# A change to a kernel

A Trainium2 kernel in Tile for eight cores. Each change is traced through the code before it is run; then its result is given, and at the end why.

## The inputs

From the reference program:

~~~python
D_MODEL = 2048
BATCH = 1
SEQ = 256
DEPTH = 1
CHUNK = 64
Q_BLOCK = 128
MEM_LEN = 256
EPS = 1e-6
CONV_WIDTH = 1024
SHORT_CONV_K = 3
DIFF_HEADS = 8
DIFF_QK_DIM = 64
DIFF_V_DIM = 2 * DIFF_QK_DIM
DIFF_QK_WIDTH = DIFF_HEADS * 2 * DIFF_QK_DIM
DIFF_WIDTH = DIFF_HEADS * DIFF_V_DIM
CROSS_HEADS = 4
CROSS_HEAD_DIM = 256
CROSS_WIDTH = CROSS_HEADS * CROSS_HEAD_DIM
N_BRANCH = 3
D_FF = 5632
FFN_CONV_K = 3
IN_SPLITS = (CONV_WIDTH, CONV_WIDTH, CONV_WIDTH, DIFF_QK_WIDTH, DIFF_QK_WIDTH, DIFF_WIDTH, CROSS_WIDTH)
IN_WIDTH = sum(IN_SPLITS)
IN_OFFSETS = tuple(int(o) for o in np.cumsum(IN_SPLITS)[:-1])
kernel_name = "hybrid_gated_conv_diffattn_memxattn_block"
_drawn_inputs = setup_float32
def setup_float32(seed: int = 0) -> dict:
    key = jax.random.key(0)
    ks = jax.random.split(key, 26)
    def nrm(k, shape, scale):
        return jax.random.normal(k, shape, jnp.float32) * scale
    def gain(k, shape):
        return 1.0 + 0.05 * jax.random.normal(k, shape, jnp.float32)
    L, D = DEPTH, D_MODEL
    return {
        "x": nrm(ks[0], (BATCH, SEQ, D), 1.0),
        "mem": nrm(ks[1], (BATCH, MEM_LEN, D), 1.0),
        "g_mix_pre": gain(ks[2], (L, D)),
        "w_in": nrm(ks[3], (L, D, IN_WIDTH), D ** -0.5),
        "w_gate": nrm(ks[4], (L, D, N_BRANCH * D), D ** -0.5),
        "b_gate": nrm(ks[5], (L, N_BRANCH * D), 0.02),
        "conv_w": nrm(ks[6], (L, SHORT_CONV_K, CONV_WIDTH), SHORT_CONV_K ** -0.5),
        "w_conv_out": nrm(ks[7], (L, CONV_WIDTH, D), CONV_WIDTH ** -0.5),
        "lambda_q1": nrm(ks[8], (L, DIFF_QK_DIM), 0.1),
        "lambda_k1": nrm(ks[9], (L, DIFF_QK_DIM), 0.1),
        "lambda_q2": nrm(ks[10], (L, DIFF_QK_DIM), 0.1),
        "lambda_k2": nrm(ks[11], (L, DIFF_QK_DIM), 0.1),
        "g_diff_sub": gain(ks[12], (L, DIFF_V_DIM)),
        "w_diff_out": nrm(ks[13], (L, DIFF_WIDTH, D), DIFF_WIDTH ** -0.5),
        "g_mem": gain(ks[14], (L, D)),
        "w_mem_kv": nrm(ks[15], (L, D, 2 * CROSS_WIDTH), D ** -0.5),
        "w_cross_out": nrm(ks[16], (L, CROSS_WIDTH, D), CROSS_WIDTH ** -0.5),
        "w_o": nrm(ks[17], (L, D, D), D ** -0.5),
        "g_mix_post": gain(ks[18], (L, D)),
        "g_ffn_pre": gain(ks[19], (L, D)),
        "w_up": nrm(ks[20], (L, D, 2 * D_FF), D ** -0.5),
        "ffn_conv_w": nrm(ks[21], (L, FFN_CONV_K, 2 * D_FF), FFN_CONV_K ** -0.5),
        "w_down": nrm(ks[22], (L, D_FF, D), D_FF ** -0.5),
        "g_ffn_post": gain(ks[23], (L, D)),
    }
def setup_float32(seed=0):
    import zlib
    import numpy as np
    out = dict(_drawn_inputs(seed))
    spreads = {}
    factors = {'b_gate': 8.0, 'lambda_k1': 8.0, 'lambda_q2': 8.0, 'g_mem': 8.0}
    for name, (base, spread) in spreads.items():
        noise = np.random.default_rng([zlib.crc32(name.encode()), seed]).standard_normal(out[name].shape)
        drawn = base * np.exp(spread * noise) if base else spread * noise
        out[name] = __import__('jax').numpy.asarray(drawn.astype(out[name].dtype))
    for name, factor in factors.items():
        out[name] = (out[name] * factor).astype(out[name].dtype)
    return out
def setup_inputs():
    return {k: jnp.asarray(v).astype(jnp.bfloat16) for k, v in setup_float32(0).items()}
~~~

## The kernel

This version passes the check below.

~~~python
from contextlib import ExitStack
from concourse import bass, mybir
from concourse.libnrt import PhysicalAddress, get_dma_mask_from_physical, logical_to_physical_core_id
from concourse.masks import make_identity
BF = mybir.dt.bfloat16
F32 = mybir.dt.float32
ACT = mybir.ActivationFunctionType
ALU = mybir.AluOpType
AX = mybir.AxisListType
GROUPS = [list(range(8))]
EPS = 1e-6
def input_shard_spec():
    ax = ("core_a", "core_b", "hbm")
    return {
        "x": (None, None, ax),
        "mem": (None, None, ax),
        "g_mem": (None, ax),
        "conv_w": (None, None, ax),
        "w_conv_out": (None, None, ax),
        "w_diff_out": (None, None, ax),
        "w_cross_out": (None, None, ax),
        "w_o": (None, None, ax),
        "w_down": (None, None, ax),
        "g_ffn_post": (None, ax),
        "g_mix_post": (None, ax),
    }
def kernel(tc, ins, outs):
    nc = tc.nc
    V, S, G, T, SY = nc.vector, nc.scalar, nc.gpsimd, nc.tensor, nc.sync
    es = ExitStack()
    es.enter_context(tc.manual_schedule(engines={mybir.EngineType.PE, mybir.EngineType.DVE, mybir.EngineType.Activation, mybir.EngineType.Pool}))
    P = es.enter_context(tc.tile_pool(name="persist", bufs=1))
    PS = es.enter_context(tc.tile_pool(name="ps", bufs=8, space=bass.MemoryType.PSUM))
    def psum(dtype=F32):
        n = 512 if dtype == F32 else 1024
        return PS.tile([128, n], dtype, tag="ps", name="ps")
    def tt(out, a, b, op, eng=None):
        return (eng or V).tensor_tensor(out=out, in0=a, in1=b, op=op)
    def ts(out, a, s1, s2, op0, op1=None):
        if op1 is None:
            return V.tensor_scalar(out=out, in0=a, scalar1=s1, scalar2=None, op0=op0)
        return V.tensor_scalar(out=out, in0=a, scalar1=s1, scalar2=s2, op0=op0, op1=op1)
    def stt(out, a, s, b, op0, op1):
        return V.scalar_tensor_tensor(out=out, in0=a, scalar=s, in1=b, op0=op0, op1=op1)
    def act(out, a, f, **kw):
        return S.activation(out=out, in_=a, func=f, **kw)
    pid = SY.partition_id()
    pair_col = pid * 128 + (pid % 2) * 896
    GX = P.tile([128, 40, 256], BF, name="GX")
    Gt = GX[:, 0:24, :].rearrange("p (b r) f -> p b r f", b=3)
    Mt = GX[:, 24:40, :].rearrange("p (r h) (j f) -> p r h j f", h=2, j=2)
    G01 = GX[:, 0:32, :].rearrange("p (g h r) (c f) -> p g h r c f", g=2, h=2, c=2)
    G2 = GX[:, 32:40, :].rearrange("p a b -> p (a b)").rearrange("p (h r f) -> p h r f", h=2, r=8)
    def ga(b, r, h):
        return G2[:, h, r, :] if b == 2 else G01[:, b // 3, h, r, b % 3, :]
    Zt = P.tile([128, 8, 2, 2, 128], BF, name="Zt")
    Sx = P.tile([128, 2, 256], F32, name="Sx")
    STG = P.tile([128, 2, 8, 1], F32, name="STG")
    STB = P.tile([128, 2, 8, 2], F32, name="STB")
    STX = P.tile([128, 2, 8, 2], F32, name="STX")
    msx = P.tile([128, 2], F32, name="msx")
    WO3 = P.tile([128, 24, 256], BF, name="wout")
    w_out = [WO3[:, i * 8:i * 8 + 8, :] for i in range(3)]
    X2 = WO3[:, 0:16, :].rearrange("p (r t) f -> p r t f", t=2)
    w_o = P.tile([128, 16, 256], BF, name="wo")
    Ft = w_o.rearrange("p (r t) f -> p r t f", t=2)
    SSx = P.tile([128, 2, 8, 2], F32, name="SSx")
    GH = P.tile([128, 4, 256], BF, name="GH")
    w_up = [P.tile([128, 8, 1408], BF, name="wup0"), None]
    xg2 = P.tile([128, 16, 256], BF, name="xg2")
    PT = P.tile([128, 128], F32, name="PT")
    PRa = P.tile([18, 128], BF, name="PRa")
    PRm = P.tile([16, 128], BF, name="PRm")
    PRb = P.tile([64, 128], BF, name="PRb")
    idb = P.tile([128, 128], BF, name="idb")
    idf = P.tile([128, 128], F32, name="idf")
    onesf = P.tile([128, 128], F32, name="onesf")
    onesb = P.tile([128, 128], BF, name="onesb")
    rbc = P.tile([128, 256], F32, name="rbc")
    rA = P.tile([128, 2, 128], BF, name="rA")
    r2 = P.tile([128, 2, 128], F32, name="r2")
    rT = P.tile([128, 2], F32, name="rT")
    half = P.tile([128, 8], F32, name="halfc")
    xoT = P.tile([128, 2, 256], BF, name="xoT")
    gpost = P.tile([128, 256], BF, name="gpost")
    gates = P.tile([128, 6, 256], BF, name="gates")
    mT = P.tile([128, 2, 2, 128], BF, name="mT")
    zb = P.tile([128, 2, 2, 128], BF, name="zb")
    qz = P.tile([128, 2, 256], BF, name="qz")
    kT = P.tile([128, 256], BF, name="kT")
    XV = P.tile([128, 256], BF, name="XV")
    xq = P.tile([128, 256], BF, name="xq")
    kc = P.tile([128, 256], BF, name="kc")
    XM = P.tile([128, 256], BF, name="XM")
    ccn = P.tile([128, 256], BF, name="ccn")
    cvn = P.tile([128, 256], BF, name="cvn")
    GW = P.tile([128, 48, 256], BF, name="GW")
    w_g = [GW[:, i * 16:i * 16 + 16, :] for i in range(3)]
    w_dn = GW[:, 0:40, :].rearrange("p (b c) n -> p b c n", b=5)
    w_dh = GW[:, 40:44, :]
    xg = P.tile([128, 16, 256], BF, name="xg")
    h2 = xg.rearrange("p a f -> p (a f)").rearrange("p (h k f) -> p h k f", h=2, k=16)
    ot = xg.rearrange("p a f -> p (a f)").rearrange("p (t d) -> p t d", t=2)
    ecm = tc.tile_pool(name="early", bufs=1)
    E = ecm.__enter__()
    xo = E.tile([128, 2, 256], BF, name="xo")
    memo = E.tile([128, 2, 256], BF, name="memo")
    lam4 = E.tile([1, 4, 64], BF, name="lam4")
    w_pr = [E.tile([128, 16, 256], BF, name=f"wpr{i}") for i in range(3)]
    w_cb = E.tile([128, 16, 128], BF, name="wcb")
    R = [E.tile([128, 2, 256], BF, name=f"rp{i}") for i in range(4)]
    w_pr.append(E.tile([128, 16, 256], BF, name="wpr3"))
    moT = E.tile([128, 2, 256], BF, name="moT")
    memT = GX[:, 24:40, :]
    inflight = []
    params = []
    win = [6.0]
    SYNC = mybir.DependencyInfo(mybir.DependencyClass.Sync, mybir.DependencyReason.DATA)
    def wload(out, in_, cost):
        ins_ = SY.dma_start(out=out, in_=in_)
        tot = cost
        for prev, c in reversed(inflight):
            if tot + c > win[0]:
                tc.add_manual_dep(ins_.ins, prev, SYNC, reason="bounded prefetch")
                break
            tot += c
        inflight.append((ins_.ins.name, cost))
        if params:
            params.pop(0)()
    def load_row(eng, dst, n):
        eng.dma_start(out=dst, in_=ins[n][0].rearrange("(a b) -> a b", b=128))
    def load_pair(i, part=range(4)):
        src_, off = ((ins["w_in"], 3072), (ins["w_in"], 5120), (ins["w_mem_kv"], 0), (ins["w_in"], 1024))[i]
        src = src_[0].rearrange("(k p) c -> p k c", p=128)[:, :, bass.ds(pair_col + off, 256)]
        for q in part:
            ks = slice(q * 4, q * 4 + 4) if i else slice(q % 2 * 8 + q // 2, q % 2 * 8 + 8, 2)
            wload(w_pr[i][:, ks], src[:, ks], 0.79)
    def load_cb():
        src = ins["w_in"][0].rearrange("(k p) c -> p k c", p=128)[:, :, bass.ds(pid * 128, 128)]
        for q in range(4):
            wload(w_cb[:, q * 4:q * 4 + 4], src[:, q * 4:q * 4 + 4], 0.73)
    def load_gate(i):
        src = ins["w_gate"][0].rearrange("(k p) c -> p k c", p=128)[:, :, bass.ds(pid * 256 + i * 2048, 256)]
        for q in range(4):
            wload(w_g[i][:, q * 4:q * 4 + 4], src[:, q * 4:q * 4 + 4], 0.79)
    R_MIX, R_MEM, R_FFN, R_BG, R_CW, R_SUB, R_GO, R_FG, R_FV, R_FH, R_GF = 0, 16, 32, 64, 70, 73, 74, 76, 91, 106, 109
    S.dma_start(out=xo[:], in_=ins["x"][0].rearrange("(t p) d -> p t d", p=128))
    load_row(S, PRa[0:16], "g_mix_pre")
    S.dma_start(out=PRa[16:18], in_=ins["g_mem"][0].rearrange("(a b) -> a b", b=128))
    make_identity(nc, idb[:])
    V.memset(PRb[:], 0.0)
    V.memset(onesf[:], 1.0)
    make_identity(nc, idf[:])
    G.memset(half[:], -0.5)
    V.memset(onesb[:], 1.0)
    V.memset(qz[64:128, 0, :], 0.0)
    V.memset(qz[0:64, 1, :], 0.0)
    B0 = 64
    fcw = ins["ffn_conv_w"][0].rearrange("t (h c) -> t h c", h=2)
    def prow(r, n, src):
        SY.dma_start(out=PRb[r - B0:r - B0 + n, :], in_=src)
    def fold(src):
        return src.rearrange("(a b) -> a b", b=128)
    load_pair(0, (0, 1, 2))
    win[0] = 3.3
    c1cm = tc.collective(replica_groups=GROUPS, sems=80, shared_outs=[X2, Ft, SSx[:], GH[:], STX[:], xg2[:], GX[:], Zt[:], Sx[:], STG[:], STB[:], qz[:], kT[:], XV[:], xq[:], kc[:], XM[:], ccn[:], cvn[:]])
    c1 = c1cm.__enter__()
    sent = {}
    def send(cc, sem, pieces, to=range(8)):
        n_eng = 16 // len(to)
        for arm in tc.SwitchCoreId([mybir.EngineType.Pool], n=256):
            me = arm.logical % 8
            base = arm.logical - me
            phys = [logical_to_physical_core_id(base + r, arm.node_id_4 & 1, trn_type="TRN2") for r in range(8)]
            taken, tr = 0, []
            reach = {d: get_dma_mask_from_physical(phys[me], phys[d]) for d in (me ^ t for t in to)}
            for d in sorted(reach, key=lambda d: bin(reach[d]).count("1")):
                free = reach[d] & ~taken
                mask = sum(1 << e for e in [e for e in range(16) if free >> e & 1][:n_eng])
                taken |= mask
                pa = PhysicalAddress.from_phys(phys[d])
                mine = [(src, bass.Dst(dst, rid=pa.rid, pnc=pa.pnc, write_sem=cc.sems[sem].sem)) for src, dst in pieces(me, d)]
                if len(mine) == 1:
                    tr.append(bass.RemoteDMATransfer(dma_engine_mask=mask, srcs=[mine[0][0]], dsts=[mine[0][1]], alu_op=0))
                else:
                    tr.append(bass.RemoteDMATransfer(dma_engine_mask=mask, pieces=[([bass.Src(s_)], [d_]) for s_, d_ in mine], alu_op=0))
            local = cc.sems[len(cc.sems) // 2 + sem]
            cc.remote_dma_fused(tr, local_sem=local)
        sent.setdefault((id(cc), sem), []).append([src for d in range(2) for src, _ in pieces(d, d ^ to[0])])
        return 16
    def finish(cc, sems):
        for sem in sems:
            parts = sent[id(cc), sem]
            cc.wait_inc(cc.sems[len(cc.sems) // 2 + sem], 16 * len(parts), acquire_for_writing=sum(parts, []), block_collective=True)
    def allgather(cc, dst, src, sem, acq):
        inc = send(cc, sem, lambda me, d: [(src, dst(me))])
        cc.wait_inc(cc.sems[sem], inc, acquire=[acq])
    def col(r):
        return PT[:, r:r + 1]
    own = E.tile([128, 2, 2], F32, name="own")
    def own_stats(i, src, dve):
        for t in range(2):
            junk = E.tile([128, 256], BF, tag=f"junk{i}", name="junk")
            if dve:
                V.scalar_tensor_tensor(out=junk[:], in0=src[:, t], scalar=1.0, in1=src[:, t], op0=ALU.mult, op1=ALU.mult, accum_out=own[:, i, t:t + 1])
            else:
                act(junk[:], src[:, t], ACT.Square, accum_out=own[:, i, t:t + 1])
    def own_T(src):
        p = psum(BF)
        for j in range(2):
            for t in range(2):
                T.transpose(p[:, j * 256 + t * 128:j * 256 + t * 128 + 128], src[:, t, j * 128:(j + 1) * 128], idb[:])
        return p
    def norm_stat(rc, ms, i):
        sq = E.tile([128, 2], F32, tag="sq", bufs=2, name="sq")
        V.tensor_reduce(out=sq[:], in_=STX[:, i].rearrange("p r t -> p t r"), axis=AX.X, op=ALU.add)
        ts(ms, sq[:], 1.0 / 2048, EPS, ALU.mult, ALU.add)
        tt(rc, ms, half[:, 0:2], ALU.pow, eng=G)
    def bcast(dst, c, n):
        dg = E.tile([128, 2, 128], F32, tag="diag", name="diag")
        for t in range(2):
            ts(dg[:, t, :], idf[:], c[:, t:t + 1], None, ALU.mult)
        p = psum()
        for t in range(2):
            T.matmul(p[:, t * 128:(t + 1) * 128], lhsT=onesf[:], rhs=dg[:, t, :], start=True, stop=True)
        act(dst, p[:, 0:256], ACT.Copy)
    EO = [k for j in range(2) for k in range(j, 16, 2)]
    def proj(w, src, p, cols=slice(0, 128)):
        for k in range(16):
            T.matmul(p, lhsT=w[:, k, cols], rhs=src[:, k, :], start=(k == 0), stop=(k == 15))
    def spin(n):
        w = psum()
        for _ in range(n):
            T.matmul(w[:, 0:128], lhsT=idb[:], rhs=idb[:], start=True, stop=True)
    S.preload_act_table(ACT.Exp)
    spin(24)
    px = [psum(BF) for _ in range(2)]
    for j in range(2):
        for t in range(2):
            T.transpose(px[j][:, t * 128:t * 128 + 128], xo[:, t, j * 128:(j + 1) * 128], idb[:])
    own_stats(0, xo, False)
    V.tensor_copy(out=xoT[:, 0], in_=px[0][:, 0:256])
    inc = send(c1, 16, lambda me, d: [(xoT[:, 0], xg2[:, 2 * me])])
    c1.wait_inc(c1.sems[16], inc, acquire=[xg2[:, 0:16:2]])
    mark = V.tensor_copy(out=xoT[:, 1], in_=px[1][:, 0:256])
    inc = send(c1, 9, lambda me, d: [(xoT[:, 1, 0:128], xg2[:, 2 * me + 1, 0:128])])
    c1.wait_inc(c1.sems[9], inc, acquire=[xg2[:, 1:16:2, 0:128]])
    inc = send(c1, 39, lambda me, d: [(xoT[:, 1, 128:256], xg2[:, 2 * me + 1, 128:256]), (own[:, 0], STX[:, 0, me])])
    c1.wait_inc(c1.sems[39], inc, acquire=[xg2[:, 1:16:2, 128:256], STX[:, 0]])
    inflight.clear()
    inflight.append((mark.ins.name, 9.0))
    wload(memo[:], ins["mem"][0].rearrange("(t p) d -> p t d", p=128), 0.36)
    load_pair(0, (3,))
    load_row(SY, PRm[0:16], "g_ffn_pre")
    for i, n in enumerate(("lambda_q1", "lambda_k1", "lambda_q2", "lambda_k2")):
        G.dma_start(out=lam4[:, i, :], in_=ins[n][:, :])
    G.dma_start(out=PRb[R_SUB - B0:R_SUB - B0 + 1, :], in_=ins["g_diff_sub"][:, :])
    G.dma_start(out=PRb[R_CW - B0:R_CW - B0 + 3, :], in_=ins["conv_w"][0])
    G.dma_start(out=PRb[R_GO - B0:R_GO - B0 + 2, :], in_=fold(ins["g_mix_post"][0]))
    params += [lambda i=i: prow(R_BG + 2 * i, 2, fold(ins["b_gate"][0][bass.ds(pid * 256 + i * 2048, 256)])) for i in range(3)]
    params.append(lambda: prow(R_GF, 2, fold(ins["g_ffn_pre"][0][bass.ds(pid * 256, 256)])))
    for r, h in ((R_FG, 0), (R_FV, 1)):
        for t in range(3):
            params.append(lambda r=r, h=h, t=t: prow(r + 5 * t, 5, fold(fcw[t, h, bass.ds(pid * 704, 640)])))
    for h in range(2):
        params.append(lambda h=h: SY.dma_start(out=PRb[R_FH - B0:R_FH - B0 + 3, h * 64:h * 64 + 64], in_=fcw[:, h, bass.ds(pid * 704 + 640, 64)]))
    load_pair(1)
    load_pair(2)
    load_pair(3)
    load_cb()
    load_gate(1)
    load_gate(2)
    load_gate(0)
    for i, n in ((1, "w_diff_out"), (2, "w_cross_out"), (0, "w_conv_out")):
        src = ins[n][0].rearrange("(k p) c -> p k c", p=128)
        for q in range(2):
            wload(w_out[i][:, q * 4:q * 4 + 4], src[:, q * 4:q * 4 + 4], 0.79)
    wov = ins["w_o"][0].rearrange("(k p) c -> p k c", p=128)
    for q in range(4):
        wload(w_o[:, q * 4:q * 4 + 4], wov[:, q * 4:q * 4 + 4], 0.79)
    upv = ins["w_up"][0].rearrange("(k p) c -> p k c", p=128)
    def load_up_a():
        for k in range(0, 16, 2):
            for lo, off in ((0, 0), (768, 5632)):
                wload(w_up[k // 8][:, k % 8:k % 8 + 2, lo:lo + 384], upv[:, k:k + 2, bass.ds(pid * 704 + off, 384)], 0.59)
    def load_up_b():
        for k in range(0, 16, 2):
            for lo, n, off, c in ((384, 320, 384, 0.5), (1152, 256, 5632 + 384, 0.4)):
                wload(w_up[k // 8][:, k % 8:k % 8 + 2, lo:lo + n], upv[:, k:k + 2, bass.ds(pid * 704 + off, n)], c)
            if k % 4 == 2:
                wload(w_up[k // 8][:, k % 8 - 2:k % 8 + 2, 704:768], upv[:, k - 2:k + 2, bass.ds(pid * 704 + 5632 + 640, 64)], 0.37)
    ptp = psum(BF)
    T.transpose(ptp[:, 0:18], PRa[:], idb[0:18, 0:18])
    V.tensor_copy(out=PT[:, 0:18], in_=ptp[:, 0:18])
    spin(40)
    def scale_x(j, tok):
        for i, k in enumerate(range(j, 16, 2)):
            if i % 3 < 2:
                ts(xg[:, k, tok], xg2[:, k, tok], col(R_MIX + k), None, ALU.mult)
            else:
                act(xg[:, k, tok], xg2[:, k, tok], ACT.Copy, scale=col(R_MIX + k))
    scale_x(0, slice(0, 256))
    pp = psum()
    def pair0(ks, tok, cs=range(2)):
        for c in cs:
            for k in ks:
                T.matmul(pp[:, c * 256 + tok.start:c * 256 + tok.stop], lhsT=w_pr[0][:, k, c * 128:c * 128 + 128], rhs=xg[:, k, tok],
                         start=(k == 0 and c == 0), stop=(k == 15), skip_group_check=True)
    pair0(EO[:8], slice(0, 256), (0,))
    px = own_T(memo)
    pair0(EO[:8], slice(0, 256), (1,))
    own_stats(1, memo, False)
    scale_x(1, slice(0, 128))
    pair0(EO[8:], slice(0, 128))
    for j in range(2):
        ts(moT[:, j], px[:, j * 256:(j + 1) * 256], col(R_MEM + j), None, ALU.mult)
    norm_stat(rT[:], msx[:], 0)
    inc = send(c1, 15, lambda me, d: [(moT.rearrange("p a b -> p (a b)"), memT[:, 2 * me:2 * me + 2].rearrange("p a b -> p (a b)")), (own[:, 1], STX[:, 1, me])])
    c1.wait_inc(c1.sems[15], inc, acquire=[memT, STX[:, 1]])
    scale_x(1, slice(128, 256))
    pair0(EO[8:], slice(128, 256))
    rM = E.tile([128, 2], F32, name="rM")
    msm = E.tile([128, 2], F32, name="msm")
    rmb = E.tile([128, 256], F32, name="rmb")
    lp = E.tile([1, 2, 64], F32, name="lp")
    ls = E.tile([1, 2], F32, name="ls")
    le = E.tile([1, 4], F32, name="le")
    nlam = E.tile([128, 1], F32, name="nlam")
    vv = E.tile([128, 2, 128], BF, name="vv")
    pd = E.tile([128, 2, 2, 256], BF, name="pd")
    G.memset(pd[:], 0.0)
    def pair_mm(i, src):
        ps2 = psum()
        for c in range(2):
            proj(w_pr[i], src, ps2[:, c * 256:(c + 1) * 256], slice(c * 128, c * 128 + 128))
        return ps2
    def pair_send(i, ps2, rb, dsts, acq):
        tt(R[i][:], ps2[:].rearrange("p (c f) -> p c f", c=2), rb[:].unsqueeze(1).broadcast_to([128, 2, 256]), ALU.mult)
        inc = send(c1, 10 + i, lambda me, d: dsts(me % 2, R[i][:, d % 2]), to=[0, 1])
        c1.wait_inc(c1.sems[10 + i], inc, acquire=acq)
    bcast(rbc[:], rT, "r")
    ptp = psum(BF)
    T.transpose(ptp[:, 0:16], PRm[:], idb[0:16, 0:16])
    pair_send(0, pp, rbc, lambda kind, r: [(r[0:64], qz[0:64, 0]), (r[64:128], qz[64:128, 1])] if kind == 0 else [(r, kT[:])], [qz[:], kT[:]])
    V.tensor_copy(out=PT[:, 32:48], in_=ptp[:, 0:16])
    for i in range(2):
        tt(lp[:, i, :], lam4[:, 2 * i, :], lam4[:, 2 * i + 1, :], ALU.mult)
    V.tensor_reduce(out=ls[:], in_=lp[:], axis=AX.X, op=ALU.add)
    act(le[:, 0:2], ls[:], ACT.Exp)
    tt(le[:, 2:3], le[:, 1:2], le[:, 0:1], ALU.subtract)
    ts(le[:, 2:3], le[:, 2:3], -0.2, None, ALU.add)
    hb = P.tile([128, 6], F32, name="hb")
    ggo = P.tile([128, 2], F32, name="ggo")
    go5 = P.tile([128, 2], F32, name="go5")
    HS = [slice(0, 128), slice(128, 256)]
    gps = {}
    def gate_mm(b, h, p=None, js=range(2)):
        p = gps[b, h] = gps.get((b, h)) or (psum() if p is None else p)
        for j in js:
            for k in range(16):
                T.matmul(p[:, j * 128:(j + 1) * 128], lhsT=w_g[b][:, k, j * 128:(j + 1) * 128], rhs=xg[:, k, HS[h]],
                         start=(k == 0), stop=(k == 15))
    def gate_ev(b, h):
        gt = P.tile([128, 2, 128], F32, tag="gt", bufs=2, name="gth")
        tt(gt[:], gps[b, h][:, 0:256].rearrange("p (j f) -> p j f", j=2), rbc[:, HS[h]].unsqueeze(1).broadcast_to([128, 2, 128]), ALU.mult)
        for j in range(2):
            act(gates[:, b * 2 + j, HS[h]], gt[:, j], ACT.Tanh, scale=0.5, bias=hb[:, b * 2 + j:b * 2 + j + 1])
    def gate_half(b, h):
        gate_mm(b, h)
        gate_ev(b, h)
    pp = pair_mm(1, xg)
    pair_send(1, pp, rbc, lambda kind, r: [(r, XV[:] if kind == 0 else xq[:])], [XV[:], xq[:]])
    pl = psum()
    T.matmul(pl[:, 0:1], lhsT=onesf[0:1, :], rhs=le[:, 2:3], start=True, stop=True)
    V.tensor_copy(out=nlam[:], in_=pl[:, 0:1])
    norm_stat(rM[:], msm[:], 1)
    dgm = E.tile([128, 2, 128], F32, tag="diag", name="dgm")
    for t in range(2):
        ts(dgm[:, t, :], idf[:], rM[:, t:t + 1], None, ALU.mult)
    pscore = []
    for t2 in range(2):
        nk = 128 * (t2 + 1)
        p = psum()
        pv = p.rearrange("p (c k) -> p c k", c=2)
        for c2_ in range(2):
            T.matmul(pv[:, c2_, 0:nk], lhsT=qz[:, c2_, t2 * 128:(t2 + 1) * 128], rhs=kT[:, 0:nk], start=True, stop=True)
        pscore.append(pv)
    mx = E.tile([128, 2, 2], F32, name="mx")
    nb = E.tile([128, 2, 2], F32, name="nb")
    sm = E.tile([128, 2, 2], F32, name="sm")
    rs = E.tile([128, 2, 2], F32, name="rs")
    aa = E.tile([128, 2, 256], BF, name="aa")
    aT = E.tile([128, 2, 256], BF, name="aT")
    def soft(t):
        nk = 128 * (t + 1)
        pv = pscore[t]
        for hh in range(2):
            n = nk - 64 + 64 * hh
            hs = slice(hh * 64, hh * 64 + 64)
            V.tensor_reduce(out=mx[hs, t, :], in_=pv[hs, :, 0:n], axis=AX.X, op=ALU.max)
        ts(nb[:, t, :], mx[:, t, :], -0.125, None, ALU.mult)
        for hh in range(2):
            n = nk - 64 + 64 * hh
            hs = slice(hh * 64, hh * 64 + 64)
            for c in range(2):
                act(pd[hs, t, c, 0:n], pv[hs, c, 0:n], ACT.Exp, scale=0.125, bias=nb[hs, t, c:c + 1], accum_out=sm[hs, t, c:c + 1])
    def soft2(t):
        nk = 128 * (t + 1)
        V.reciprocal(out=rs[:, t, :], in_=sm[:, t, :])
        tt(rs[:, t, 1:2], rs[:, t, 1:2], nlam[:], ALU.mult)
        ta = P.tile([128, 256], F32, tag="gt", bufs=2, name="ta")
        ts(ta[:, 0:nk], pd[:, t, 1, 0:nk], rs[:, t, 1:2], None, ALU.mult)
        stt(aa[:, t, 0:nk], pd[:, t, 0, 0:nk], rs[:, t, 0:1], ta[:, 0:nk], ALU.mult, ALU.add)
    soft(0)
    pm = psum()
    proj(w_pr[2], memT, pm[:, 0:256], slice(0, 128))
    pq = psum()
    for t in range(2):
        T.matmul(pq[:, t * 128:(t + 1) * 128], lhsT=onesf[:], rhs=dgm[:, t, :], start=True, stop=True)
    act(rmb[:], pq[:, 0:256], ACT.Copy)
    proj(w_pr[2], memT, pm[:, 256:512], slice(128, 256))
    soft(1)
    pair_send(2, pm, rmb, lambda kind, r: [(r, kc[:] if kind == 0 else XM[:])], [kc[:], XM[:]])
    soft2(0)
    soft2(1)
    vc = E.tile([128, 2, 128], BF, name="vc")
    def token_major(dst, src):
        p = psum(BF)
        for t in range(2):
            T.transpose(p[:, t * 128:(t + 1) * 128], src[:, t * 128:(t + 1) * 128], idb[:])
        act(dst.rearrange("p a b -> p (a b)"), p[:, 0:256], ACT.Copy)
    so = E.tile([128, 2], F32, name="so")
    ro = E.tile([128, 2], F32, name="ro")
    jk = E.tile([128, 128], BF, name="jk")
    on = E.tile([128, 2, 128], BF, name="on")
    token_major(vv, XV)
    pp = psum()
    proj(w_pr[3], xg, pp[:, 0:256], slice(0, 128))
    def pair3b(ks):
        for k in ks:
            T.matmul(pp[:, 256:512], lhsT=w_pr[3][:, k, 128:256], rhs=xg[:, k, :], start=(k == 0), stop=(k == 15))
    pair3b(range(0, 8))
    p2 = psum(BF)
    T.transpose(p2[:, 0:128], aa[:, 0, 0:128], idb[:])
    for kb in range(2):
        T.transpose(p2[:, 128 + kb * 128:256 + kb * 128], aa[:, 1, kb * 128:(kb + 1) * 128], idb[:])
    V.tensor_copy(out=aT[:, 0, :], in_=p2[:, 0:256])
    V.tensor_copy(out=aT[:, 1, 128:256], in_=p2[:, 256:384])
    So = E.tile([128, 2, 256], F32, name="So")
    p = psum()
    for t2 in range(2):
        T.matmul(p[:, t2 * 256:(t2 + 1) * 256], lhsT=xq[:, t2 * 128:(t2 + 1) * 128], rhs=kc[:], start=True, stop=True)
    act(So.rearrange("p a b -> p (a b)"), p[:], ACT.Copy)
    inc = send(c1, 0, lambda me, d: [(So[:], Sx[:])], to=[1])
    c1.wait_inc(c1.sems[0], inc, acquire=[Sx[:]])
    pair3b(range(8, 16))
    pso = psum()
    for t in range(2):
        for kb in range(t + 1):
            T.matmul(pso[:, t * 128:(t + 1) * 128], lhsT=aT[:, kb, t * 128:(t + 1) * 128], rhs=vv[:, kb, :], start=(kb == 0), stop=(kb == t))
    for t in range(2):
        act(jk[:], pso[:, t * 128:(t + 1) * 128], ACT.Square, accum_out=so[:, t:t + 1])
    ts(so[:], so[:], 1.0 / 128, EPS, ALU.mult, ALU.add)
    tt(ro[:], so[:], half[:, 0:2], ALU.pow, eng=G)
    for t in range(2):
        ts(on[:, t, :], pso[:, t * 128:(t + 1) * 128], ro[:, t:t + 1], 0.8, ALU.mult, ALU.mult)
    pair_send(3, pp, rbc, lambda kind, r: [(r, ccn[:] if kind == 0 else cvn[:])], [ccn[:], cvn[:]])
    cbn = E.tile([128, 256], BF, name="cbn")
    pcb = psum()
    proj(w_cb, xg, pcb[:, 0:256])
    p = psum(BF)
    for t2 in range(2):
        T.transpose(p[:, t2 * 128:(t2 + 1) * 128], on[:, t2, :], idb[:])
    ptp = psum(BF)
    T.transpose(ptp[:, 0:64], PRb[:], idb[0:64, 0:64])
    V.tensor_copy(out=PT[:, 64:128], in_=ptp[:, 0:64])
    ts(hb[:], PT[:, R_BG:R_BG + 6], 0.5, None, ALU.mult)
    ts(go5[:], PT[:, R_GO:R_GO + 2], 0.5, None, ALU.mult)
    tt(ggo[:], go5[:], PT[:, R_GF:R_GF + 2], ALU.mult)
    dT = E.tile([128, 256], BF, name="dT")
    ts(dT[:], p[:, 0:256], col(R_SUB), None, ALU.mult)
    allgather(c1, lambda r: Gt[:, 1, r], dT[:], 1, Gt[:, 1])
    token_major(vc, XM)
    gate_mm(1, 0)
    Ss = E.tile([128, 2, 256], F32, tag="pd", name="Ss")
    cmx = E.tile([128, 2], F32, name="cmx")
    csm = E.tile([128, 2], F32, name="csm")
    pc = Ss
    pb = E.tile([128, 2, 256], BF, name="pb")
    pT = E.tile([128, 2, 256], BF, name="pT")
    uu = E.tile([128, 258], BF, name="uu")
    cT = P.tile([128, 256], BF, name="cT")
    oT = P.tile([128, 256], BF, name="oT")
    G.memset(uu[:, 0:2], 0.0)
    def send_half(b, src, h, sem):
        allgather(c1, lambda r: Gt[:, b, r, HS[h]], src[:, HS[h]], sem, Gt[:, b, :, HS[h]])
    cy = P.tile([128, 256], F32, tag="gt", bufs=2, name="cy")
    for t in range(2):
        tt(Ss[:, t, :], So[:, t, :], Sx[:, t, :], ALU.add)
        V.tensor_reduce(out=cmx[:, t:t + 1], in_=Ss[:, t, :], axis=AX.X, op=ALU.max)
        ts(cmx[:, t:t + 1], cmx[:, t:t + 1], -0.0625, None, ALU.mult)
        act(pc[:, t, :], Ss[:, t, :], ACT.Exp, scale=0.0625, bias=cmx[:, t:t + 1], accum_out=csm[:, t:t + 1])
    tt(cbn[:], pcb[:, 0:256], rbc[:], ALU.mult)
    tt(uu[:, 2:258], ccn[:], cvn[:], ALU.mult)
    V.reciprocal(out=csm[:, 0:1], in_=csm[:, 0:1])
    ts(cy[:], uu[:, 2:258], col(R_CW + 2), None, ALU.mult)
    ts(pb[:, 0, :], pc[:, 0, :], csm[:, 0:1], None, ALU.mult)
    V.reciprocal(out=csm[:, 1:2], in_=csm[:, 1:2])
    stt(cy[:], uu[:, 1:257], col(R_CW + 1), cy[:], ALU.mult, ALU.add)
    ts(pb[:, 1, :], pc[:, 1, :], csm[:, 1:2], None, ALU.mult)
    stt(cy[:], uu[:, 0:256], col(R_CW), cy[:], ALU.mult, ALU.add)
    tt(cT[:], cy[:], cbn[:], ALU.mult)
    gate_mm(2, 0)
    p = psum(BF)
    for kb in range(2):
        for t in range(2):
            T.transpose(p[:, kb * 256 + t * 128:kb * 256 + t * 128 + 128], pb[:, t, kb * 128:(kb + 1) * 128], idb[:])
    act(pT.rearrange("p a b -> p (a b)"), p[:, 0:512], ACT.Copy)
    send_half(0, cT, 0, 3)
    gate_mm(0, 0, js=(0,))
    p = psum()
    for kb in range(2):
        T.matmul(p[:, 0:256], lhsT=vc[:, kb, :], rhs=pT[:, kb, :], start=(kb == 0), stop=(kb == 1))
    act(oT[:], p[:, 0:256], ACT.Copy)
    gate_mm(0, 0, js=(1,))
    send_half(2, oT, 0, 2)
    gate_ev(1, 0)
    gate_ev(2, 0)
    gate_ev(0, 0)
    for k in range(16):
        ts(xg2[:, k, :], xg2[:, k, :], col(R_FFN + k), None, ALU.mult)
    finish(c1, (16, 9, 39, 15, 10, 11, 12, 13, 0, 1, 2, 3))
    ecm.__exit__(None, None, None)
    L = es.enter_context(tc.tile_pool(name="late", bufs=1, reuse_waits="tile"))
    w_up[1] = L.tile([128, 8, 1408], BF, name="wup1")
    win[0] = 2.6
    load_up_a()
    load_up_b()
    wload(gpost[:], ins["g_ffn_post"][0].partition_broadcast(128), 0.2)
    dnv = ins["w_down"][0].rearrange("(c r) n -> c r n", r=704)
    mps = {}
    def branch(h, b, p):
        if b == 1:
            mps[h] = L.tile([128, 3, 2, 128], F32, tag="mp", bufs=2, name="mp")
        for j in range(2):
            for k in range(8):
                T.matmul(p[:, j * 128:(j + 1) * 128], lhsT=w_out[b][:, k, j * 128:(j + 1) * 128], rhs=Gt[:, b, k, HS[h]],
                         start=(k == 0), stop=(k == 7))
        stt(mps[h][:, b], gates[:, b * 2:b * 2 + 2, HS[h]], 1.0, p[:, 0:256].rearrange("p (j f) -> p j f", j=2), ALU.add, ALU.mult)
    def branch_add(h):
        tt(mps[h][:, 1], mps[h][:, 1], mps[h][:, 2], ALU.add)
    def branch_mm(h, j, p):
        for k in range(8):
            T.matmul(p[:, 0:128], lhsT=w_out[0][:, k, j * 128:(j + 1) * 128], rhs=Gt[:, 0, k, HS[h]],
                     start=(k == 0), stop=(k == 7))
    def branch_out(h, j, p):
        mp = mps[h]
        stt(mp[:, 0, j], gates[:, j, HS[h]], 1.0, p[:, 0:128], ALU.add, ALU.mult)
        tt(mT[:, h, j], mp[:, 1, j], mp[:, 0, j], ALU.add)
        allgather(c1, lambda r: Mt[:, r, h, j], mT[:, h, j], 4 + h + 15 * j, Mt[:, :, h, j])
    branch(0, 1, psum())
    gate_mm(1, 1, js=(0,))
    branch(0, 2, psum())
    branch_add(0)
    gate_mm(1, 1, js=(1,))
    for j in range(2):
        p = psum()
        branch_mm(0, j, p)
        branch_out(0, j, p)
    send_half(2, oT, 1, 17)
    send_half(0, cT, 1, 18)
    gate_ev(1, 1)
    gate_half(2, 1)
    zg = L.tile([128, 2, 2, 128], BF, name="zg")
    epsc = L.tile([128, 1], F32, name="epsc")
    G.memset(epsc[:], EPS)
    prs = []
    rc = L.tile([128, 2], F32, name="rc")
    rq = L.tile([128, 2], F32, name="rq")
    st = L.tile([128, 2, 1], F32, name="st")
    stb = L.tile([128, 2, 2], F32, name="stb")
    B = [psum() for _ in range(8)]
    pm = B[2]
    def wo(h, pz):
        pa = pm[:, h * 4:h * 4 + 4]
        for q in range(2):
            for j in range(2):
                for k in range(q, 16, 2):
                    T.matmul(pz[j][:, 0:128], lhsT=w_o[:, k, j * 128:(j + 1) * 128], rhs=Mt[:, k // 2, h, k % 2, :],
                             start=(k == 0), stop=(k == 15))
        pr = L.tile([128, 3, 2, 128], BF, tag="pr", bufs=2, name="pr")
        prs.append(pr)
        ts(zb[:, h, 0, :], pz[0][:, 0:128], ggo[:, 0:1], None, ALU.mult)
        for j in range(2):
            act(pr[:, 0, j], pz[j][:, 0:128], ACT.Square, scale=0.5)
        ts(zb[:, h, 1, :], pz[1][:, 0:128], ggo[:, 1:2], None, ALU.mult)
        def z_send(j):
            allgather(c1, lambda r: Zt[:, r, h, j], zb[:, h, j], 6 + h + 15 * j, Zt[:, :, h, j])
        z_send(0)
        for j in range(2):
            T.matmul(pa[:, 0:1], lhsT=pr[:, 0, j, :], rhs=onesb[:, 0:1], start=(j == 0), stop=(j == 1))
        V.tensor_copy(out=st[:, h, 0:1], in_=pa[:, 0:1])
        allgather(c1, lambda r: STG[:, h, r, 0:1], st[:, h, 0:1], 23 + h, STG[:, h])
        z_send(1)
    def wo_prod(h, pz):
        pr = prs[h]
        for j in range(2):
            ts(zg[:, h, j, :], pz[j][:, 0:128], go5[:, j:j + 1], None, ALU.mult)
        tt(pr[:, 1], zg[:, h], xoT[:, :, HS[h]], ALU.mult)
        return tt(pr[:, 2], zg[:, h], zg[:, h], ALU.mult)
    def wo_stat2(h):
        pa = pm[:, h * 4:h * 4 + 4]
        for q in (1, 2):
            for j in range(2):
                T.matmul(pa[:, q:q + 1], lhsT=prs[h][:, q, j, :], rhs=onesb[:, 0:1], start=(j == 0), stop=(j == 1))
        V.tensor_copy(out=stb[:, h], in_=pa[:, 1:3])
        allgather(c1, lambda r: STB[:, h, r], stb[:, h], 8 + 6 * h, STB[:, h])
    def combine_pre(h):
        sg = L.tile([128, 4], F32, tag="sg", bufs=2, name="sg")
        V.tensor_reduce(out=sg[:, 0:1], in_=STG[:, h, :, 0], axis=AX.X, op=ALU.add)
        ts(sg[:, 1:2], sg[:, 0:1], 1.0 / 2048, EPS, ALU.mult, ALU.add)
        tt(rc[:, h:h + 1], sg[:, 1:2], half[:, 0:1], ALU.pow, eng=G)
    dgbs = {}
    def combine_dg(h):
        dgbs[h] = L.tile([128, 128], BF, tag="dgb", bufs=2, name="dgb")
        ts(dgbs[h][:], idb[:], rc[:, h:h + 1], None, ALU.mult)
    def combine_mm(h):
        pa = pm[:, 128 + h * 128:256 + h * 128]
        T.matmul(pa, lhsT=onesb[:], rhs=dgbs[h][:], start=True, stop=True)
        act(rA[:, h, :], pa, ACT.Copy)
    def combine2(h, between=()):
        steps = list(between)
        sb = L.tile([128, 2], F32, tag="sb", bufs=2, name="sb")
        tq = L.tile([128, 1], F32, tag="tq", bufs=2, name="tq")
        rch = rc[:, h:h + 1]
        for f in (lambda: V.tensor_reduce(out=sb[:], in_=STB[:, h].rearrange("p r q -> p q r"), axis=AX.X, op=ALU.add),
                  lambda: tt(tq[:], sb[:, 1:2], rch, ALU.mult),
                  lambda: stt(tq[:], sb[:, 0:1], 2.0, tq[:], ALU.mult, ALU.add),
                  lambda: tt(tq[:], tq[:], rch, ALU.mult),
                  lambda: stt(tq[:], tq[:], 1.0 / 2048, msx[:, h:h + 1], ALU.mult, ALU.add)):
            f()
            if steps:
                steps.pop(0)()
        tt(rq[:, h:h + 1], tq[:], half[:, 0:1], ALU.pow, eng=G)
    dgfs = {}
    def combine2b_dg(h):
        dgfs[h] = L.tile([128, 128], F32, tag="dgf", bufs=2, name="dgf")
        ts(dgfs[h][:], idf[:], rq[:, h:h + 1], None, ALU.mult)
    def combine2b(h):
        pa = pm[:, 128 + h * 128:256 + h * 128]
        T.matmul(pa, lhsT=onesf[:], rhs=dgfs[h][:], start=True, stop=True)
        act(r2[:, h, :], pa, ACT.Copy)
    def h2_steps(h, k, n):
        zr = L.tile([128, 4, 128], BF, tag="zr", bufs=2, name="zr")
        zin = Zt[:, k // 2:(k + n) // 2, h]
        return (lambda: tt(zr[:, 0:n].rearrange("p (r j) f -> p r j f", j=2), zin, rA[:, h, :].unsqueeze(1).unsqueeze(1).broadcast_to([128, n // 2, 2, 128]), ALU.mult),
                lambda: tt(h2[:, h, k:k + n, :], zr[:, 0:n], xg2[:, k:k + n, HS[h]], ALU.add))
    def make_h2(h, k, n):
        for f in h2_steps(h, k, n):
            f()
    un = L.tile([128, 11, 258], BF, name="un")
    G.memset(un[:, :, 0:2], 0.0)
    def lw(k, lo):
        return w_up[k // 8][:, k % 8, lo:lo + 128]
    avs = {}
    FG, FV, FH = R_FG, R_FV, R_FH
    class Blk:
        def __init__(self, b, h, p):
            self.b, self.h, self.p = b, h, p
            self.nc_ = 2 if b < 5 else 1
            self.pool = (h, b) in ((0, 0), (0, 1), (0, 2), (0, 3), (1, 0), (1, 1))
            self.taps = ([[col(FG + 5 * t + b) for t in range(3)], [col(FV + 5 * t + b) for t in range(3)]]
                         if b < 5 else [[col(FH + t) for t in range(3)]])
        def s1(self):
            b, o, n = self.b, self.h * 128, self.nc_
            i = 2 * b
            if n == 2:
                tt(un[:, i:i + 2, o + 2:o + 130], self.p.rearrange("p (c f) -> p c f", c=2),
                   r2[:, self.h, :].unsqueeze(1).broadcast_to([128, 2, 128]), ALU.mult)
            else:
                tt(un[:, i, o + 2:o + 130], self.p, r2[:, self.h, :], ALU.mult)
            self.y2 = L.tile([128, 2, 128], BF, tag="y2", bufs=4, name="y2")
            for c in range(n):
                act(self.y2[:, c], un[:, i + c, o + 2:o + 130], ACT.Copy, scale=self.taps[c][2])
        def s2a(self):
            o, n, i = self.h * 128, self.nc_, 2 * self.b
            y = self.y = L.tile([128, 2, 128], F32, tag="y", bufs=4, name="y")
            th = self.th = L.tile([128, 128], F32, tag="th", bufs=4, name="th")
            mine = range(1 if n == 1 or self.pool else 2)
            for t, prev in ((1, self.y2), (0, y)):
                for c in mine:
                    stt(y[:, c], un[:, i + c, o + t:o + t + 128], self.taps[c][t], prev[:, c], ALU.mult, ALU.add)
            if n == 1:
                act(y[0:64, 1], y[64:128, 0], ACT.Copy)
                act(th[0:64], y[0:64, 0], ACT.Tanh, scale=0.5)
                return
            act(th[:], y[:, 0], ACT.Tanh, scale=0.5)
            if self.pool:
                yv = L.tile([128, 2, 128], F32, tag="yv", bufs=3, name="yv")
                for t in range(2):
                    act(yv[:, t], un[:, i + 1, o + t:o + t + 128], ACT.Copy, scale=self.taps[1][t])
                tt(yv[:, 0], yv[:, 0], yv[:, 1], ALU.add, eng=G)
                tt(y[:, 1], yv[:, 0], self.y2[:, 1], ALU.add, eng=G)
        def s2b(self):
            b, h, n, y, th = self.b, self.h, self.nc_, self.y, self.th
            if n == 1:
                stt(th[0:64], th[0:64], 1.0, y[0:64, 0], ALU.add, ALU.mult)
                ah = L.tile([64, 128], BF, tag="ah", bufs=2, name="ah")
                tt(ah[:], th[0:64], y[0:64, 1], ALU.mult)
                allgather(c1, lambda r: GH[64 * (r % 2):64 * (r % 2) + 64, r // 2, HS[h]], ah[:], 28 + h * 4, GH[:, :, HS[h]])
                return
            stt(th[:], th[:], 1.0, y[:, 0], ALU.add, ALU.mult)
            g_ = b // 3
            eng = G if self.pool else V
            if b == 2:
                av = L.tile([128, 128], BF, tag="av2", bufs=2, name="av2")
                tt(av[:], th[:], y[:, 1], ALU.mult, eng=eng)
                allgather(c1, lambda r: G2[:, h, r], av[:], 26 + h * 4, G2[:, h])
            elif (h, g_) == (1, 1):
                av = L.tile([128, 128], BF, tag="av3", bufs=2, name="av3")
                tt(av[:], th[:], y[:, 1], ALU.mult, eng=eng)
                allgather(c1, lambda r: G01[:, g_, h, r, b % 3], av[:], 31 if b == 3 else 37, G01[:, g_, h, :, b % 3])
            else:
                if b in (0, 3):
                    avs[h, g_] = L.tile([128, 2, 128], BF, tag="av", bufs=3, name="av")
                av = avs[h, g_]
                tt(av[:, b % 3], th[:], y[:, 1], ALU.mult, eng=eng)
                if b % 3 == 1:
                    allgather(c1, lambda r: G01[:, g_, h, r], av[:], 25 + h * 4 + g_ * 2, G01[:, g_, h])
    blks = {}
    def s1(h, b):
        blks[h, b] = Blk(b, h, acc(h, b))
        blks[h, b].s1()
    def s2a(h, b):
        blks[h, b].s2a()
    def s2b(h, b):
        blks[h, b].s2b()
    UPB = {(0, 0): (5, 0), (0, 1): (5, 256), (0, 2): (6, 0), (0, 3): (0, 0), (0, 4): (1, 0), (0, 5): (0, 256),
           (1, 0): (7, 0), (1, 1): (5, 0), (1, 2): (6, 256), (1, 3): (3, 0), (1, 4): (4, 0), (1, 5): (7, 256)}
    def acc(h, b):
        i, lo = UPB[h, b]
        return B[i][:, lo:lo + (256 if b < 5 else 128)]
    def up(h, b, ks):
        for c in range(2 if b < 5 else 1):
            for k in ks:
                T.matmul(acc(h, b)[:, c * 128:c * 128 + 128], lhsT=lw(k, c * 768 + b * 128 if b < 5 else 640), rhs=h2[:, h, k, :],
                         start=(k == 0 and (h == 1 or b not in (1, 5)) and c == 0), stop=(k == 15), skip_group_check=True)
    x2T = L.tile([128, 2, 256], BF, name="x2T")
    x2o = L.tile([128, 2, 256], BF, name="x2o")
    zr2 = L.tile([128, 2, 128], F32, name="zr2")
    def x2_step(i):
        hh = i // 2
        if i % 2 == 0:
            tt(zr2[:], zg[:, hh], rA[:, hh, :].unsqueeze(1).broadcast_to([128, 2, 128]), ALU.mult, eng=G)
        else:
            tt(x2T[:, :, HS[hh]], zr2[:], xoT[:, :, HS[hh]], ALU.add, eng=G)
    def fill(n):
        for _ in range(n):
            T.matmul(B[7][:, 384:512], lhsT=idb[:], rhs=idb[:], start=True, stop=True)
    def x2_own(t):
        px = B[4 - t][:, 0:512].bitcast(BF)
        for j in range(2):
            T.transpose(px[:, j * 128:j * 128 + 128], x2T[:, j, HS[t]], idb[:])
        act(x2o[:, t], px[:, 0:256], ACT.Copy)
        allgather(c1, lambda r: X2[:, r, t], x2o[:, t], 33 + 3 * t, X2[:, :, t])
    wo(0, B[0:2])
    branch(1, 1, B[3])
    branch(1, 2, B[4])
    gate_mm(0, 1, B[7])
    for b in range(5):
        src = dnv[:, b * 128:(b + 1) * 128, :].rearrange("c p n -> p c n")
        for q in range(2):
            wload(w_dn[:, b, q * 4:q * 4 + 4], src[:, q * 4:q * 4 + 4], 0.79)
    for h in range(2):
        wload(w_dh[h * 64:h * 64 + 64], dnv[h::2, 640:704, :].rearrange("c p n -> p c n"), 0.37)
    combine_pre(0)
    branch_add(1)
    combine_dg(0)
    combine_mm(0)
    branch_mm(1, 0, B[3])
    gate_ev(0, 1)
    make_h2(0, 0, 2)
    make_h2(0, 2, 2)
    branch_out(1, 0, B[3])
    branch_mm(1, 1, B[4])
    make_h2(0, 4, 4)
    branch_out(1, 1, B[4])
    make_h2(0, 8, 4)
    wo_prod(0, B[0:2])
    x2_step(0)
    x2_step(1)
    make_h2(0, 12, 4)
    for q in range(0, 8, 4):
        for b in range(3):
            up(0, b, range(q, q + 4))
    wo_stat2(0)
    wo(1, B[3:5])
    for b in range(3):
        up(0, b, range(8, 12))
    combine2(0)
    combine2b_dg(0)
    wo_prod(1, B[3:5])
    up(0, 0, range(12, 16))
    up(0, 2, range(12, 16))
    combine2b(0)
    up(0, 1, range(12, 16))
    s1(0, 0)
    wo_stat2(1)
    s1(0, 2)
    for b in range(3, 6):
        up(0, b, range(0, 4))
    combine_pre(1)
    s1(0, 1)
    s2a(0, 0)
    for b in range(3, 6):
        up(0, b, range(4, 8))
    combine_dg(1)
    combine_mm(1)
    for b in range(3, 6):
        up(0, b, range(8, 12))
    x2_step(2)
    x2_step(3)
    s2b(0, 0)
    s2a(0, 2)
    up(0, 3, range(12, 16))
    combine2(1, (lambda: make_h2(1, 0, 4), lambda: s1(0, 3), lambda: make_h2(1, 4, 4)))
    up(0, 4, range(12, 16))
    up(0, 5, range(12, 16))
    x2_own(0)
    x2_own(1)
    s2b(0, 2)
    make_h2(1, 8, 4)
    combine2b_dg(1)
    make_h2(1, 12, 4)
    s1(0, 4)
    s2a(0, 1)
    s1(0, 5)
    s2b(0, 1)
    for q in range(0, 8, 4):
        for b in range(3):
            up(1, b, range(q, q + 4))
    combine2b(1)
    s2a(0, 3)
    up(1, 0, range(8, 16))
    s1(1, 0)
    s2b(0, 3)
    s2a(0, 4)
    up(1, 2, range(8, 16))
    s1(1, 2)
    s2b(0, 4)
    s2a(0, 5)
    s2a(1, 0)
    s2b(0, 5)
    up(1, 1, range(8, 16))
    s1(1, 1)
    s2b(1, 0)
    prev = 2
    for cur, after in ((1, 3), (3, 4), (4, 5)):
        up(1, after, range(16))
        s2a(1, prev)
        s1(1, after)
        s2b(1, prev)
        prev = cur
    s2a(1, 4)
    s2a(1, 5)
    s2b(1, 4)
    s2b(1, 5)
    S.preload_act_table(ACT.Sqrt)
    ov = outs[0][0].rearrange("(t p) d -> p t d", p=128)
    pay = L.tile([128, 2, 256], BF, name="pay")
    ss = L.tile([128, 2, 2], F32, name="ssd")
    G.memset(ss[:], 0.0)
    def down_out(t, p, j0, n, sem):
        jd = L.tile([128, 256], BF, tag="jd", bufs=2, name="jd")
        lo = j0 * 128
        dst = slice(j0, j0 + n)
        src = ss[:, t, dst]
        cols = slice(lo, lo + n * 128)
        def square():
            act(jd[:, 0:n * 128], p[:, 0:n * 128], ACT.Square, scale=0.5, accum_out=ss[:, t, j0:j0 + 1])
        def scale():
            stt(pay[:, t, cols], p[:, 0:n * 128], 0.5, gpost[:, cols], ALU.mult, ALU.mult)
        def y_piece(r):
            return (pay[:, t, cols], Ft[:, r, t, cols])
        def s_piece(r):
            return (src, SSx[:, t, r, dst])
        if t and j0:
            scale()
            inc = send(c1, sem, lambda r, d: [y_piece(r)])
            square()
            inc += send(c1, sem, lambda r, d: [s_piece(r)])
        else:
            square()
            scale()
            inc = send(c1, sem, lambda r, d: [y_piece(r), s_piece(r)])
        c1.wait_inc(c1.sems[sem], inc, acquire=[Ft[:, :, t, cols], SSx[:, t, :, dst]])
    def down0(p):
        for b in range(5):
            for c in range(8):
                T.matmul(p[:, 0:256], lhsT=ga(b, c, 0), rhs=w_dn[:, b, c, :], start=(b == 0 and c == 0), stop=False)
        for c in range(4):
            T.matmul(p[:, 0:256], lhsT=GH[:, c, HS[0]], rhs=w_dh[:, c, :], start=False, stop=(c == 3))
        down_out(0, p, 0, 2, 34)
    def down1(ps):
        def mm(lhsT, rhs, js, **kw):
            for j in js:
                T.matmul(ps[j][:, 0:128], lhsT=lhsT, rhs=rhs[:, j * 128:j * 128 + 128], **kw)
        for b in (2, 0, 1):
            for c in range(8):
                mm(ga(b, c, 1), w_dn[:, b, c, :], (0, 1), start=(b == 2 and c == 0), stop=False)
        for j in range(2):
            for b in (3, 4):
                for c in range(8):
                    mm(ga(b, c, 1), w_dn[:, b, c, :], (j,), start=False, stop=False)
            for c in range(4):
                mm(GH[:, c, HS[1]], w_dh[:, c, :], (j,), start=False, stop=(c == 3))
            down_out(1, ps[j], j, 1, 35 + 3 * j)
    sts = [L.tile([128, 3], F32, name=f"st3_{t}") for t in range(2)]
    def final_stat(t):
        V.tensor_reduce(out=sts[t][:, 0:1], in_=SSx[:, t].rearrange("p r j -> p (r j)"), axis=AX.X, op=ALU.add)
        act(sts[t][:, 2:3], sts[t][:, 0:1], ACT.Sqrt, scale=1.0 / 2048, bias=epsc[:, 0:1])
    def final_rec(t):
        V.reciprocal(out=sts[t][:, 2:3], in_=sts[t][:, 2:3])
    def final(t):
        r = sts[t][:, 2:3]
        ov4 = ot[:, t, :].rearrange("p (r f) -> p r f", f=256)
        tm = L.tile([128, 8, 256], BF, tag="tm", bufs=2, name="tm")
        def out(lo, hi, eng=SY):
            eng.dma_start(out=ov[:, t, lo * 256:hi * 256], in_=ot[:, t, lo * 256:hi * 256])
        ts(tm[:, 7], Ft[:, 7, t], r, None, ALU.mult)
        act(tm[:, 2:4], Ft[:, 2:4, t], ACT.Copy, scale=r)
        act(tm[:, 4:6], Ft[:, 4:6, t], ACT.Copy, scale=r)
        ts(tm[:, 0:2], Ft[:, 0:2, t], r, None, ALU.mult)
        ts(tm[:, 6], Ft[:, 6, t], r, None, ALU.mult)
        for q in (7, 6):
            tt(ov4[:, q], tm[:, q], X2[:, q, t, :], ALU.add, eng=G)
        tt(ov4[:, 0:2], tm[:, 0:2], X2[:, 0:2, t, :], ALU.add)
        if t:
            out(0, 2)
        tt(ov4[:, 2:4], tm[:, 2:4], X2[:, 2:4, t, :], ALU.add)
        out(2 if t else 0, 4)
        if not t:
            final_stat(1)
        tt(ov4[:, 4:6], tm[:, 4:6], X2[:, 4:6, t, :], ALU.add)
        if t:
            out(4, 6)
            out(6, 8, S)
        else:
            final_rec(1)
            out(4, 8)
    down0(psum())
    down1([psum(), psum()])
    final_stat(0)
    final_rec(0)
    final(0)
    final(1)
    finish(c1, (17, 18, 4, 5, 6, 7, 8, 14, 19, 20, 21, 22, 23, 24) + tuple(range(25, 39)))
    c1cm.__exit__(None, None, None)
    es.close()
~~~

## The check

Each version is built for the chip and then run in the instruction-level simulator with its race detector on. The run must end, and the outputs must be finite and agree with the reference within bounds. A version can fail by a data race, a semaphore race, a deadlock, NaN or inf, wrong values, a read of memory that it has not written, or a refusal by the build. The simulator fills memory that was never written with NaN and refuses most reads of bytes that still belong to an earlier tile. Tile gives a tile its slot at its first write; tiles of one tag take their slots in the order in which the code first writes them, while other ready work may be reordered; a deadlock over slots is found when the kernel is built. The race detector takes semaphore waits and drains, with what follows from them, as order. Queue order serves between TensorE's matmuls and transposes, except in the row-tile case below; on another engine it does not order a compute instruction's write after an earlier compute instruction's read, whatever the distance. It also counts as data races, when nothing orders them, two engines on one PSUM bank and 32-partition quadrant, reads included; two matmuls from different row tiles of one tiling mode into one bank and quadrant; and two Pool instructions in which different Q7 cores both read or both write the same 16 partitions, the cores being counted from each operand's start partition. A wait on an engine's compute instruction covers its earlier compute instructions. Most reads of SBUF or PSUM bytes last written under another tensor's name are refused, padding included.

## Change 1, to the kernel above

~~~diff
--- before.py
+++ after.py
@@ -870,21 +870,20 @@
     pay = L.tile([128, 2, 256], BF, name="pay")
     ss = L.tile([128, 2, 2], F32, name="ssd")
     G.memset(ss[:], 0.0)
-    def down_out(t, p, j0, n, sem):
+    def down_out(t, p, j, lo, hi, sem):
+        n = hi - lo
         jd = L.tile([128, 256], BF, tag="jd", bufs=2, name="jd")
-        lo = j0 * 128
-        dst = slice(j0, j0 + n)
-        src = ss[:, t, dst]
-        cols = slice(lo, lo + n * 128)
+        src = ss[:, t, j:j + 1]
+        cols = slice(lo, hi)
         def square():
-            act(jd[:, 0:n * 128], p[:, 0:n * 128], ACT.Square, scale=0.5, accum_out=ss[:, t, j0:j0 + 1])
+            act(jd[:, 0:n], p[:, 0:n], ACT.Square, scale=0.5, accum_out=src)
         def scale():
-            stt(pay[:, t, cols], p[:, 0:n * 128], 0.5, gpost[:, cols], ALU.mult, ALU.mult)
+            stt(pay[:, t, cols], p[:, 0:n], 0.5, gpost[:, cols], ALU.mult, ALU.mult)
         def y_piece(r):
             return (pay[:, t, cols], Ft[:, r, t, cols])
         def s_piece(r):
-            return (src, SSx[:, t, r, dst])
-        if t and j0:
+            return (src, SSx[:, t, r, j:j + 1])
+        if t and j:
             scale()
             inc = send(c1, sem, lambda r, d: [y_piece(r)])
             square()
@@ -893,28 +892,23 @@
             square()
             scale()
             inc = send(c1, sem, lambda r, d: [y_piece(r), s_piece(r)])
-        c1.wait_inc(c1.sems[sem], inc, acquire=[Ft[:, :, t, cols], SSx[:, t, :, dst]])
+        c1.wait_inc(c1.sems[sem], inc, acquire=[Ft[:, :, t, cols], SSx[:, t, :, j:j + 1]])
     def down0(p):
         for b in range(5):
             for c in range(8):
                 T.matmul(p[:, 0:256], lhsT=ga(b, c, 0), rhs=w_dn[:, b, c, :], start=(b == 0 and c == 0), stop=False)
         for c in range(4):
             T.matmul(p[:, 0:256], lhsT=GH[:, c, HS[0]], rhs=w_dh[:, c, :], start=False, stop=(c == 3))
-        down_out(0, p, 0, 2, 34)
+        down_out(0, p, 0, 0, 256, 34)
     def down1(ps):
-        def mm(lhsT, rhs, js, **kw):
-            for j in js:
-                T.matmul(ps[j][:, 0:128], lhsT=lhsT, rhs=rhs[:, j * 128:j * 128 + 128], **kw)
-        for b in (2, 0, 1):
-            for c in range(8):
-                mm(ga(b, c, 1), w_dn[:, b, c, :], (0, 1), start=(b == 2 and c == 0), stop=False)
-        for j in range(2):
-            for b in (3, 4):
+        for j, (lo, hi) in enumerate(((0, 176), (176, 256))):
+            n = hi - lo
+            for b in (2, 0, 1, 3, 4):
                 for c in range(8):
-                    mm(ga(b, c, 1), w_dn[:, b, c, :], (j,), start=False, stop=False)
+                    T.matmul(ps[j][:, 0:n], lhsT=ga(b, c, 1), rhs=w_dn[:, b, c, lo:hi], start=(b == 2 and c == 0), stop=False)
             for c in range(4):
-                mm(GH[:, c, HS[1]], w_dh[:, c, :], (j,), start=False, stop=(c == 3))
-            down_out(1, ps[j], j, 1, 35 + 3 * j)
+                T.matmul(ps[j][:, 0:n], lhsT=GH[:, c, HS[1]], rhs=w_dh[:, c, lo:hi], start=False, stop=(c == 3))
+            down_out(1, ps[j], j, lo, hi, 35 + 3 * j)
     sts = [L.tile([128, 3], F32, name=f"st3_{t}") for t in range(2)]
     def final_stat(t):
         V.tensor_reduce(out=sts[t][:, 0:1], in_=SSx[:, t].rearrange("p r j -> p (r j)"), axis=AX.X, op=ALU.add)
~~~

### Trace

1. Hunks in the diff's order.
   - `down_out` takes `(t, p, j, lo, hi, sem)`; `n` becomes a column count, `src` is `ss[:, t, j:j + 1]`, and `cols` is `slice(lo, hi)`.
   - `square` and `scale` use `p[:, 0:n]` and `jd[:, 0:n]`; the accumulator goes to `src`.
   - `s_piece` writes `SSx[:, t, r, j:j + 1]`; the branch test becomes `if t and j`.
   - The `wait_inc` acquire is narrowed to `SSx[:, t, :, j:j + 1]`.
   - `down0` calls `down_out(0, p, 0, 0, 256, 34)`.
   - `down1` loses its helper `mm` and splits the 256 columns as 0:176 and 176:256, with the whole sum for `ps[0]` before that for `ps[1]`; the semaphores stay 35 and 38.

2. PSUM widths and groups. `down0` still fills `p[:, 0:256]` in one bank. In `down1`, j = 0 has n = 176 (704 bytes) and j = 1 has n = 80 (320 bytes), each in its own `psum()` tile of one 2 KiB bank. For j = 0 the first matmul is b = 2, c = 0 with `start` true. The middle ones, such as b = 1, c = 4, have it false. The last is c = 3 on `GH` with `stop` true. That makes 40 + 4 matmuls, and no second group opens in the bank. j = 1 repeats this in the other bank, so its `start` clears bits only there. The sums are complete.

3. Does ScalarE or VectorE meet TensorE in one bank? `down_out(1, ps[0], ...)` reads `ps[0]` while TensorE fills `ps[1]`. The Trainium skill's PSUM page ties the collision to bank and quadrant, and these are two banks. `square` and `scale` both read the same bank from ScalarE and VectorE. Both still read one tile, and Tile serializes any same-bank pair of two engines within a tensor. No new pairing arises.

4. Can the new order on TensorE hang? `ps[0]` now reads blocks 3 and 4 and `GH` before `ps[1]` reads blocks 2, 0 and 1. Those reads wait on arrivals for semaphores 31, 37 and 32, among others. Their sends were issued in `s2b(1, 3)`, `s2b(1, 4)` and `s2b(1, 5)`, all written before `down0`, and they depend on `up` matmuls written before `down0`. No earlier send needs a `down1` matmul, so no cycle is formed. The cost is only a longer wait.

5. The payload. With t = 1, j = 0, `pay[:, 1, 0:176]` goes to `Ft[:, r, 1, 0:176]`, 352 bytes per partition. With j = 1, `pay[:, 1, 176:256]` goes to `Ft[:, r, 1, 176:256]`, 160 bytes. With t = 0 it is 0:256. Together these cover every column of `Ft` for both t. `gpost[:, cols]` and `w_dn[:, b, c, lo:hi]` use the same column numbers, and `rhs` is 176 or 80 wide to match the output. bf16 column 176 starts at byte 352, element aligned. Values of `Ft` agree with the whole product.

6. Semaphores. Call t = 0 makes one send on 34, inc = 16. Call t = 1, j = 0 takes the `else` branch, one send on 35, inc = 16. Call t = 1, j = 1 makes two sends on 38, inc = 32. These are the counts as before, because `t and j` is true exactly where `t and j0` was. `finish` counts `len(parts)` per semaphore: 1, 1 and 2. Nothing shifts here.

7. The `jd` tag has two slots and three tiles in all. ScalarE writes all three and nothing reads them, so the third waits for the first's release, which needs only its own `square`. `square` for t = 0 writes 256 columns, then 176, then 80.

8. The statistics. `ss` is [128, 2, 2], cleared by `G.memset(ss[:], 0.0)`. The earlier call for t = 0 had j0 = 0 and n = 2, so `dst` was 0:2. It sent `ss[:, 0, 0:2]`, the sum in column 0 and the memset's zero in column 1, into `SSx[:, 0, r, 0:2]`. Now j = 0 gives `ss[:, 0, 0:1]` into `SSx[:, 0, r, 0:1]`, 4 bytes per sender rather than 8. For t = 1 the two calls write columns 0 and 1. What then writes `SSx[:, 0, r, 1]`?

9. Search for a writer. `SSx` is a persist tile with no other alias: `Ft` is a view of `w_o` and `X2` of `WO3`. It occurs in `shared_outs`, in `s_piece`, in the acquire and in `final_stat`. There is no memset on it; the memset is on the local `ss`. Being in `shared_outs` names it as a remote target, and no printed line shows data put there by that. So the 8 words `SSx[:, 0, 0:8, 1]` in each partition have no writer on any core.

10. Is that column read? `final_stat(0)` runs `V.tensor_reduce(out=sts[t][:, 0:1], in_=SSx[:, t].rearrange("p r j -> p (r j)"), ...)`. For t = 0 this takes 16 fp32 values: r = 0 gives columns 0 and 1, and so on to r = 7. Eight of them are unwritten. `SSx` comes from `persist`, opened before every other SBUF pool and with `bufs=1`, so no earlier tile's bytes lie there. They hold the simulator's NaN fill. The sum is NaN, the Sqrt and reciprocal of it are NaN, and `final(0)` multiplies every `Ft[:, :, 0]` by it.

11. The t = 1 reduction reads 16 values, all written through 35 and 38, so its row blocks are right. The acquire for t = 0 matches the narrower write, so no remote write is left unordered.

12. Weighing. The matmul split, the payload, the banks and the semaphore counts hold. The single fault is on every schedule: `final_stat(0)` adds eight words per partition that no one writes since the t = 0 call stopped sending the zero column. The bytes belong to no earlier tile, so the expected form is NaN in `sts[0]` and then in the first 128 output rows. A report naming it as an unwritten read is the second possibility. The forecast is failure by NaN at the first `tensor_reduce` of `SSx`.

Verdict before the run: it produces NaN or inf (chance of passing: 3 in 100).

### Result

The version read memory that it had not written, or went out of bounds.

~~~text
concourse.bass_interp.WorkerFailure: Worker process crashed during simulation: 1 (exit code 1), 3 (exit code 1), 8 (exit code 1)
Worker 1 raised RuntimeError: Attempt to read data for sbuf tensor SSx_113 (id: 15) accessed memory that's partially uninitialized
(The other workers' errors are in this exception's `raised`, and on stderr.)
~~~

## Trying a fix

Steps 8 to 10 already find this fault: the message's `SSx_113` is the persist tile `SSx`, and its "partially uninitialized" part is `SSx[:, 0, 0:8, 1]`, read by `final_stat(0)`. The repair makes that reduction take only column 0, which the narrowed send fills.

~~~diff
--- before.py
+++ after.py
@@ -912,5 +912,6 @@
     sts = [L.tile([128, 3], F32, name=f"st3_{t}") for t in range(2)]
     def final_stat(t):
-        V.tensor_reduce(out=sts[t][:, 0:1], in_=SSx[:, t].rearrange("p r j -> p (r j)"), axis=AX.X, op=ALU.add)
+        parts = SSx[:, t].rearrange("p r j -> p (r j)") if t else SSx[:, t, :, 0]
+        V.tensor_reduce(out=sts[t][:, 0:1], in_=parts, axis=AX.X, op=ALU.add)
         act(sts[t][:, 2:3], sts[t][:, 0:1], ACT.Sqrt, scale=1.0 / 2048, bias=epsc[:, 0:1])
     def final_rec(t):
~~~

`final_stat(0)` now adds eight written words, one whole-row sum per sender, and waits for semaphore 34 through the matching acquire; `final_stat(1)` still adds sixteen. The view is indexed like `STG[:, h, :, 0]`, already reduced in `combine_pre`, though that one has step 1 and this one step 2. No count or space changes. What remains is a second fault hidden behind the first, perhaps in the 176 and 80 column pieces, whose slices are disjoint and complete, so a pass is expected. Chance of passing: 92 in 100.

The patched version passed the check.

The pass confirms that the eight unwritten words were the whole fault in the simulator; the patched version was not run on a chip. The patch cures it: `final_stat(0)` adds the eight words that arrive and leaves out those that carried only zeros. No order is added, and the split and the narrowed send both stay. Sending `ss[:, 0, 0:2]` again for t = 0 would have been another place to mend.

## Why change 1 failed

The rule that a version can fail by a read of unwritten bytes comes from the check. A reduction needs every word of its slice written, even one that adds only zero. Before the change `dst` was 0:2 for t = 0, so the send also carried the zero that `G.memset(ss[:], 0.0)` had put in column 1.

A chip could give wrong values too: by the code, whatever lay in those 8 words enters the sum that scales the first 128 output rows (not run).

The trace in hindsight. The trace found the cause, but not the form of the failure. Steps 8 to 10 decided it: the send shrank from two words to one while the reduction still took 16, leaving 8 unwritten.

Step 10, from "The sum is NaN" to its end, and step 12, "failure by NaN at the first `tensor_reduce` of `SSx`", are false for this run, and so is the verdict "it produces NaN or inf": the simulator refused the read as partially uninitialized, before any sum was formed. Step 12 had ranked that as "the second possibility".

The patched version passed with the uneven 176/80 split, its payload and the new matmul order all in place, which supports steps 2 to 7 in the simulator.

To carry over. When a change narrows what a send writes into a receive buffer, compare each reader's full slice with the columns that still arrive, including those that carried only a padding zero from a memset.
